# A change to a kernel

A Trainium2 kernel in Tile. Each change is traced through the code before it is run; then its result is given, and at the end why.

## The inputs

From the reference program:

~~~python
D_MODEL = 1024
BATCH = 1
SEQ = 256
DEPTH = 2
HEAD_DIM = 64
MOBA_HEADS = D_MODEL // (2 * HEAD_DIM)
NSA_HEADS = D_MODEL // (2 * HEAD_DIM)
NSA_KV_GROUPS = 2
NSA_HPG = NSA_HEADS // NSA_KV_GROUPS
MOBA_BLOCK = 256
MOBA_TOPK = 3
CMP_LEN = 32
CMP_STRIDE = 16
SLC_BLOCK = 64
SLC_TOPN = 16
WINDOW = 512
Q_CHUNK = 128
RMS_EPS = 1e-6
NEG = -1e9
FORCE_BONUS = 1e4
MOBA_W = MOBA_HEADS * HEAD_DIM
NSA_W = NSA_HEADS * HEAD_DIM
KV_W = NSA_KV_GROUPS * HEAD_DIM
SPLITS = [MOBA_W] * 4 + [NSA_W] + [KV_W] * 6 + [3 * NSA_HEADS] + [NSA_W]
D_IN = sum(SPLITS)
kernel_name = "hybrid_moba_nsa_sandwich_adaln"
_drawn_inputs = setup_inputs
def setup_inputs(seed: int = 0) -> dict:
    key = jax.random.key(seed)
    ks = jax.random.split(key, 16)
    L, D, dh = DEPTH, D_MODEL, HEAD_DIM
    nrm = lambda k, shape, s: jax.random.normal(k, shape, jnp.float32) * s
    return {
        "x": nrm(ks[0], (BATCH, SEQ, D), 1.0),
        "c": nrm(ks[1], (BATCH, D), 1.0),
        "w_ada": nrm(ks[2], (L, D, 3 * D), D ** -0.5),
        "b_ada": nrm(ks[3], (L, 3 * D), 0.01),
        "g_pre": 1.0 + nrm(ks[4], (L, D), 0.1),
        "g_post": 1.0 + nrm(ks[5], (L, D), 0.1),
        "w_in": nrm(ks[6], (L, D, D_IN), D ** -0.5),
        "w_out": nrm(ks[7], (L, D, D), D ** -0.5),
        "pe_k": nrm(ks[8], (L, CMP_LEN, dh), 0.1),
        "pe_v": nrm(ks[9], (L, CMP_LEN, dh), 0.1),
        "w_ck1": nrm(ks[10], (L, CMP_LEN * dh, dh), (CMP_LEN * dh) ** -0.5),
        "w_ck2": nrm(ks[11], (L, dh, dh), dh ** -0.5),
        "w_cv1": nrm(ks[12], (L, CMP_LEN * dh, dh), (CMP_LEN * dh) ** -0.5),
        "w_cv2": nrm(ks[13], (L, dh, dh), dh ** -0.5),
    }
def setup_inputs(seed=0):
    import zlib
    import numpy as np
    out = dict(_drawn_inputs(seed))
    spreads = {}
    factors = {'b_ada': 3.149, 'pe_k': 8.0}
    for name, (base, spread) in spreads.items():
        noise = np.random.default_rng([zlib.crc32(name.encode()), seed]).standard_normal(out[name].shape)
        drawn = base * np.exp(spread * noise) if base else spread * noise
        out[name] = __import__('jax').numpy.asarray(drawn.astype(out[name].dtype))
    for name, factor in factors.items():
        out[name] = (out[name] * factor).astype(out[name].dtype)
    return out
~~~

## The kernel

This version passes the check below.

~~~python
import numpy as np
import concourse.bacc as bacc
import concourse.bass as bass
import concourse.tile as tile
from concourse import mybir
from concourse.bass_utils import run_bass_kernel_spmd
from concourse.masks import make_identity
F32 = mybir.dt.float32
F32R = mybir.dt.float32r
BF16 = mybir.dt.bfloat16
AF = mybir.ActivationFunctionType
OP = mybir.AluOpType
AX = mybir.AxisListType
PSUM = bass.MemoryType.PSUM
P = 128
S = 256
D = 1024
NT = S // P
KK = D // P
HD = 64
NH = 8
NG = 2
NBLK = 4
T_PAD = 16
CMP_LEN = 32
CMP_STRIDE = 16
NEG = -1e9
EPS = 1e-6
SLOPES = [2.0 ** (-(h + 1)) for h in range(NH)]
O_QM, O_KM, O_VM, O_ZM = 0, 512, 1024, 1536
O_QN = 2048
O_KC, O_VC, O_KS, O_VS, O_KW, O_VW = 2560, 2688, 2816, 2944, 3072, 3200
O_GL = 3328
O_ZN = 3352
D_IN = 3864
UNIT = 1024
STAGES = [(0, 1), (1, 1), (2, 2), (4, 2), (6, 2)]
HIGH_ENGINE = (1, 2, 2, 1, 1)
ON_VECTOR = (0, 0, 2, 2)
ADA_AT = [((1, 1), 2, 3), ((0, 0, 2, 2), 2, 3), ((6, 6), 6, 6), ((2, 5), 5, 6)]
WARM = (1, 13, 6)
PLAN = """
0zn1 0cmp0 0cmp1 0vm0 0nsa0 0nsa3 0km0 0km1 0nsa2 0nsa1 0zm0 0wo0 0gate0 0qm0 0gate1 0gate2
0qm1 0moba1 0next0 0next1:p 0moba0:s 0zm1:d 0next2 0moba2 0moba3:v 0next3 0wo1 0next4 0out0
0post0 1h0 0out1 0post1 1V00:d 1h1 1V10 0na 1A0 1V01:d 1C:d 1V11 1A1 1K:d 1Q0 1Q1 1cmp0
1cmp1 1zn1 1nsa2 1zn0 1nsa0:s 1qm0 1nsa1:t 1qm1 1gate0 1km1:d 1km0 1zm0 1nsa3:v 1moba0:tv
1moba1:tv 1gate1 1zm1 1moba2 1moba3:s 1gate2 1wo0 1wo1 1out0 1post0 1out1 1post1
""".split()
NAMES = ["x", "c", "w_ada", "b_ada", "g_pre", "g_post", "w_in", "w_out",
         "pe_k", "pe_v", "w_ck1", "w_ck2", "w_cv1", "w_cv2"]
class Trunk:
    def __init__(self, tc, ins, out):
        self.tc = tc
        self.nc = tc.nc
        self.I = ins
        self.out = out
        self.depth = ins["w_ada"].shape[0]
        self.n = 0
        self.how = ""
        self.used = set()
        self.parts, self.pv, self.z = {}, {}, [None, None]
    def pool(self, name, bufs=1, **kw):
        return self.stack.enter_context(self.tc.tile_pool(name=name, bufs=bufs, **kw))
    def nm(self, base):
        self.n += 1
        return f"{base}_{self.n}"
    def tl(self, pool, shape, tag, dtype=F32, bufs=None):
        kw = {} if bufs is None else {"bufs": bufs}
        return pool.tile(shape, dtype, name=self.nm(tag), tag=tag, **kw)
    def constants(self):
        nc = self.nc
        cp = self.cp
        self.ident = cp.tile([P, P], F32, name="ident")
        make_identity(nc, self.ident)
        self.ones = cp.tile([P, 32], F32, name="ones")
        nc.vector.memset(self.ones, 1.0)
        self.half = cp.tile([P, 1], F32, name="half")
        nc.gpsimd.memset(self.half, -0.5)
        self.csz = cp.tile([P, KK, 32], F32, name="csz")
        nc.vector.memset(self.csz, 0.0)
    def tables(self):
        nc = self.nc
        cp = self.cp
        dist = self.tl(self.wp, [P, S], "S")
        nc.gpsimd.iota(dist, pattern=[[1, S]], base=-P, channel_multiplier=-1,
                       allow_small_or_imprecise_dtypes=True)
        self.bias = cp.tile([P, NH, S], BF16, name="bias")
        for h in range(NH):
            nc.vector.tensor_scalar_mul(self.bias[:, h, :], dist, SLOPES[h])
        nc.gpsimd.affine_select(
            out=self.bias[:, :, P:], in_=self.bias[:, :, P:],
            pattern=[[0, NH], [-1, P]], compare_op=OP.is_ge, fill=NEG,
            base=0, channel_multiplier=1)
        cd = self.tl(self.wp, [P, NT, T_PAD], "S")
        nc.gpsimd.iota(cd, pattern=[[-P, NT], [CMP_STRIDE, T_PAD]], base=CMP_LEN - 1,
                       channel_multiplier=-1, allow_small_or_imprecise_dtypes=True)
        self.cbias = cp.tile([P, NT, NH, T_PAD], F32, name="cbias")
        for h in range(NH):
            nc.vector.tensor_scalar_mul(self.cbias[:, :, h, :], cd, SLOPES[h])
        for qt in range(NT):
            nc.gpsimd.affine_select(
                out=self.cbias[:, qt], in_=self.cbias[:, qt],
                pattern=[[0, NH], [-CMP_STRIDE, T_PAD]], compare_op=OP.is_ge, fill=NEG,
                base=P * qt - (CMP_LEN - 1), channel_multiplier=1)
        self.valid = cp.tile([P, NT, NH], F32, name="valid")
        nc.vector.memset(self.valid, 1.0)
        nc.gpsimd.affine_select(
            out=self.valid, in_=self.valid, pattern=[[P, NT], [0, NH]],
            compare_op=OP.is_ge, fill=0.0, base=-(CMP_LEN - 1), channel_multiplier=1)
        self.hmask = cp.tile([P, NH], F32, name="hmask")
        nc.vector.memset(self.hmask, 1.0)
        nc.gpsimd.affine_select(
            out=self.hmask, in_=self.hmask, pattern=[[-T_PAD, NH]],
            compare_op=OP.is_ge, fill=0.0, base=0, channel_multiplier=1)
        nc.gpsimd.affine_select(
            out=self.hmask, in_=self.hmask, pattern=[[T_PAD, NH]],
            compare_op=OP.is_ge, fill=0.0, base=T_PAD - 1, channel_multiplier=-1)
        self.kbd = cp.tile([P, NG, 2 * T_PAD], F32, name="kbd")
        nc.vector.memset(self.kbd, 0.0)
    def load_x_c(self):
        nc = self.nc
        self.c8 = self.cp.tile([KK, P], F32, name="c8")
        nc.sync.dma_start(self.c8, self.I["c"][0].rearrange("(k p) -> k p", p=P))
        self.x = []
        for t in range(NT):
            xt = self.cp.tile([P, D], F32, name=f"x{t}")
            nc.sync.dma_start(xt, self.I["x"][0, t * P:(t + 1) * P, :])
            self.x.append(xt)
    def silu_c(self):
        nc = self.nc
        pc = self.tl(self.ps, [P, 512], "tr", bufs=2)
        nc.tensor.transpose(pc[:, :KK], self.c8, self.ident[:KK, :KK])
        th = self.cp.tile([P, KK], F32, name="cth")
        nc.scalar.activation(th, pc[:, :KK], AF.Tanh, scale=0.5)
        self.cs = self.cp.tile([P, KK], F32, name="cs")
        nc.vector.scalar_tensor_tensor(out=self.cs, in0=th, scalar=1.0, in1=pc[:, :KK],
                                       op0=OP.add, op1=OP.mult)
        nc.vector.tensor_scalar_mul(self.cs, self.cs, 0.5)
        nc.vector.tensor_copy(self.csz[:, :, 0], self.cs)
    def load_mod_rows(self, l):
        self.rows = self.tl(self.mp, [40, P], "modrows")
        for n, a, b in (("b_ada", 0, 24), ("g_pre", 24, 32), ("g_post", 32, 40)):
            self.nc.sync.dma_start(self.rows[a:b, :],
                                   self.I[n][l].rearrange("(k p) -> k p", p=P))
    def mod_rows(self, bank=("tr", 2)):
        nc = self.nc
        pt = self.tl(self.ps, [P, 512], bank[0], bufs=bank[1])
        nc.tensor.transpose(pt[:, :40], self.rows, self.ident[:40, :40])
        mc = self.tl(self.mp, [P, 40], "modb", bufs=2)
        nc.vector.tensor_copy(mc, pt[:, :40])
        nc.vector.tensor_scalar_add(mc[:, 8:16], mc[:, 8:16], 1.0)
        self.mb = mc
        self.mod = self.tl(self.mp, [P, 24], "mod", bufs=2)
    def ada_loads(self, l, spec, slots=None):
        wv = self.I["w_ada"][l].rearrange("(k p) c -> p k c", p=P)
        nk = UNIT // (spec[0][2] * P)
        units = []
        for u in range(KK // nk):
            for part, k0, n in spec:
                if slots:
                    raw = slots[len(units)].rearrange("p (k c) -> p k c", k=nk)
                else:
                    raw = self.tl(self.rp, [P, nk, n * P], "raw")
                c0 = part * D + k0 * P
                self.nc.sync.dma_start(raw, wv[:, u * nk:(u + 1) * nk, c0:c0 + n * P])
                units.append(raw)
        return units
    def ada_on_pe(self, pm, spec, i, raw, done=0):
        n = spec[0][2]
        nk = UNIT // (n * P)
        turns = 4 // (n * len(spec))
        first = done // len(spec) * nk
        u, part = divmod(i, len(spec))
        for j in range(nk):
            k = u * nk + j
            for c in range(n):
                r = part * n + c if turns == 1 else part + 2 * (k % 2)
                self.nc.tensor.matmul(pm[32 * r:32 * r + 32, :P], self.csz[:, k, :],
                                      raw[:, j, c * P:(c + 1) * P],
                                      start=first <= k < first + turns,
                                      stop=k >= KK - turns and not done)
    def ada_on_dve(self, spec, units):
        nc = self.nc
        w = spec[0][2] * P
        nk = UNIT // w
        acc = self.tl(self.wp, [P, 512], "acc", bufs=2)
        for i, raw in enumerate(units):
            out = acc[:, (i % len(spec)) * w:(i % len(spec) + 1) * w]
            for j in range(nk):
                k = (i // len(spec)) * nk + j
                if k == 0:
                    nc.vector.tensor_scalar_mul(out, raw[:, j], self.cs[:, k:k + 1])
                else:
                    nc.vector.scalar_tensor_tensor(
                        out=out, in0=raw[:, j], scalar=self.cs[:, k:k + 1], in1=out,
                        op0=OP.mult, op1=OP.add)
        return acc
    def ada_sum(self, pm, acc, start=True):
        for j in range(4):
            self.nc.tensor.matmul(pm[32 * j:32 * j + 32, :P], self.ones,
                                  acc[:, j * P:(j + 1) * P], start=start, stop=True)
    def ada_rows(self, pm):
        ev = self.tl(self.wp, [P, P], "accr", bufs=2)
        self.nc.scalar.copy(ev, pm[:, :P])
        return ev
    def ada_cols(self, spec, ev):
        nc = self.nc
        pc = self.tl(self.ps, [P, 512], "tr", bufs=2)
        nc.tensor.transpose(pc[:, :P], ev, self.ident)
        cols = pc[:, :P].rearrange("p (j r) -> p j r", r=32)[:, :, 0]
        part, k0, n = spec[0]
        parts = len(spec)
        box = (slice(None), slice(part, part + parts), slice(k0, k0 + n))
        m = self.mod.rearrange("p (a k) -> p a k", k=KK)[box]
        at = lambda c: cols[:, c:c + parts * n].rearrange("p (a k) -> p a k", k=n)
        nc.vector.tensor_add(m, at(0), self.mb[:, :24].rearrange("p (a k) -> p a k", k=KK)[box])
        if n * parts < 4:
            nc.vector.tensor_add(m, m, at(2))
        for part, k0, n in spec:
            if part:
                c = part * 8 + k0
                gc = 24 + 8 * (part - 1) + k0
                nc.vector.tensor_mul(self.mod[:, c:c + n], self.mod[:, c:c + n],
                                     self.mb[:, gc:gc + n])
    def ada(self, l, spec, on_pe):
        units = self.ada_loads(l, spec)
        pm = self.tl(self.ps, [P, 512], "tr", bufs=2)
        if on_pe:
            for i, raw in enumerate(units):
                self.ada_on_pe(pm, spec, i, raw)
        else:
            self.ada_sum(pm, self.ada_on_dve(spec, units))
        self.ada_cols(spec, self.ada_rows(pm))
    def warm(self, n):
        pw = self.tl(self.ps, [P, 512], "av", bufs=1)
        for _ in range(n):
            self.nc.tensor.matmul(pw[:, :P], self.ident, self.ident, start=True, stop=True)
    def gate_rows(self):
        nc = self.nc
        pt = self.tl(self.ps, [P, 512], "tr", bufs=2)
        nc.tensor.transpose(pt[:KK, :P], self.mod[:, 16:24], self.ident)
        row = self.tl(self.mp, [KK, P], "grow")
        nc.scalar.copy(row, pt[:KK, :P])
        dr = self.dp.tile([KK, P], F32, name=self.nm("gdram"), tag="gdram")
        nc.sync.dma_start(dr, row)
        G = self.tl(self.mp, [P, D], "modG")
        nc.sync.dma_start(G, dr.rearrange("k p -> (k p)").unsqueeze(0).broadcast_to([P, D]))
        return G
    def rstd(self, a, b):
        nc = self.nc
        r = self.tl(self.sp, [P, 1], "rstd")
        nc.vector.scalar_tensor_tensor(out=r, in0=a, scalar=EPS, in1=b,
                                       op0=OP.add, op1=OP.add)
        nc.gpsimd.tensor_tensor(r, r, self.half, op=OP.pow)
        return r
    def square(self, junk, src, ssq):
        self.nc.scalar.activation(junk, src, AF.Square, scale=D ** -0.5, accum_out=ssq)
    def xhat_square(self, t, pool, tag):
        h = self.tl(pool, [P, D], tag)
        ssq = self.tl(self.sp, [P, 2], "ssq")
        for half in range(2):
            cs = slice(half * 512, (half + 1) * 512)
            self.square(h[:, cs], self.x[t][:, cs], ssq[:, half:half + 1])
        return h, ssq
    def xhat_scale(self, t, h, r):
        for half in range(2):
            cs = slice(half * 512, (half + 1) * 512)
            self.nc.vector.tensor_scalar_mul(h[:, cs], self.x[t][:, cs], r)
        return h
    def hnorm(self, t):
        nc = self.nc
        xh, ssq = self.xhat_square(t, self.tp, "wide")
        self.xhat_scale(t, xh, self.rstd(ssq[:, 0:1], ssq[:, 1:2]))
        hT = self.tl(self.tp, [P, KK, P], "wide")
        ts = slice(t * P, (t + 1) * P)
        for q in range(2):
            pt = self.tl(self.ps, [P, 512], "tr", bufs=2)
            ks = slice(q * 4, q * 4 + 4)
            for j in range(4):
                k = q * 4 + j
                nc.tensor.transpose(pt[:, j * P:(j + 1) * P], xh[:, k * P:(k + 1) * P], self.ident)
            for j in range(4):
                k = q * 4 + j
                src = pt[:, j * P:(j + 1) * P]
                if j % 2:
                    nc.scalar.activation(hT[:, k], src, AF.Identity, bias=self.mod[:, k:k + 1],
                                         scale=self.mod[:, 8 + k:9 + k])
                else:
                    nc.vector.tensor_scalar(hT[:, k], src, self.mod[:, 8 + k:9 + k],
                                            self.mod[:, k:k + 1], op0=OP.mult, op1=OP.add)
            nc.scalar.copy(self.hH[:, ks, ts], hT[:, ks])
            nc.vector.tensor_sub(self.hL[:, ks, ts], hT[:, ks], self.hH[:, ks, ts].bitcast(F32))
    def load(self, pieces, nk, n):
        raw = self.tl(self.rp, [P, UNIT], "raw")
        rv = raw[:, :nk * n].rearrange("p (k c) -> p k c", k=nk)
        o = 0
        for src in pieces:
            w = src.shape[-1]
            self.nc.sync.dma_start(rv[:, :, o:o + w], src)
            o += w
        return raw, nk, n
    def split_hi(self, unit, tags=None, eng=None):
        raw, nk, n = unit
        hi = self.tl(self.mp if tags else self.hp, [P, UNIT], tags[0] if tags else "hi", F32R)
        if eng == 1 or eng is None and "d" not in self.how:
            self.nc.scalar.copy(hi[:, :nk * n], raw[:, :nk * n])
        else:
            self.nc.vector.tensor_copy(hi[:, :nk * n], raw[:, :nk * n])
        return hi
    def split_lo(self, unit, hi, tags=None):
        raw, nk, n = unit
        lo = self.tl(self.mp if tags else self.hp, [P, UNIT], tags[1] if tags else "lo", F32R)
        self.nc.vector.tensor_sub(lo[:, :nk * n], raw[:, :nk * n], hi[:, :nk * n].bitcast(F32))
        return (hi[:, :nk * n].rearrange("p (k c) -> p k c", k=nk),
                lo[:, :nk * n].rearrange("p (k c) -> p k c", k=nk))
    def split(self, unit, tags=None):
        return self.split_lo(unit, self.split_hi(unit, tags), tags)
    def load_split(self, pieces, nk, n, tags=None):
        return self.split(self.load(pieces, nk, n), tags)
    def weights(self, w, cols, tags=()):
        n = sum(b - a for a, b in cols)
        step = UNIT // n
        wv = w.rearrange("(k p) c -> p k c", p=P)
        parts = []
        for k0 in range(0, KK, step):
            nk = min(step, KK - k0)
            hv, lv = self.load_split([wv[:, k0:k0 + nk, a:b] for a, b in cols], nk, n,
                                     tags[k0 // step] if k0 // step < len(tags) else None)
            parts += [(hv[:, j], lv[:, j]) for j in range(nk)]
        return parts
    def mm3(self, out, aH, aL, bH, bL, first, last):
        nc = self.nc
        nc.tensor.matmul(out, aL, bH, start=first, stop=False)
        nc.tensor.matmul(out, aH, bL, start=False, stop=False)
        nc.tensor.matmul(out, aH, bH, start=False, stop=last)
    def tok_mm(self, t, parts, evac):
        n = parts[0][0].shape[-1]
        pj = self.tl(self.ps, [P, 512], "pj", bufs=3)
        ts = slice(t * P, (t + 1) * P)
        for k in range(KK):
            hv, lv = parts[k]
            self.mm3(pj[:, :n], self.hH[:, k, ts], self.hL[:, k, ts], hv, lv, k == 0, k == KK - 1)
        evac(t, pj[:, :n])
    def col_chunk(self, l, cols, evac, t=None):
        if t in (None, 0):
            self.chunk = (self.weights(self.I["w_in"][l], cols),
                          self.tl(self.ps, [P, 512], "pj", bufs=3))
        parts, pj = self.chunk
        lo, hi = (0, S) if t is None else (t * P, (t + 1) * P)
        for b in range(2):
            bs = slice(b * P, (b + 1) * P)
            for k in range(KK):
                hv, lv = parts[k]
                self.mm3(pj[:, b * S + lo:b * S + hi], hv[:, bs], lv[:, bs],
                         self.hH[:, k, lo:hi], self.hL[:, k, lo:hi], k == 0, k == KK - 1)
        if hi == S:
            evac(pj)
    def compress_in(self, l, pj):
        nc = self.nc
        pe = self.tl(self.mp, [2 * 16, P], "pe")
        for i, n in enumerate(("pe_k", "pe_v")):
            nc.sync.dma_start(pe[16 * i:16 * i + 16, :],
                              self.I[n][l].rearrange("(m r) d -> m (r d)", r=2))
        ppe = self.tl(self.ps, [P, 512], "tr", bufs=2)
        nc.tensor.transpose(ppe[:, :32], pe, self.ident[:32, :32])
        R = self.cmpR = self.tl(self.mp, [P, 2, 8, 34], "cmpR")
        for i in range(2):
            src = pj[:, i * S:(i + 1) * S].rearrange("p (a m r) -> p a m r", m=8, r=2)
            for g in range(NG):
                for r in range(2):
                    o = R[r * HD:(r + 1) * HD, i, :, g * 16:(g + 1) * 16].rearrange("p m a -> p a m")
                    s = src[g * HD:(g + 1) * HD, :, :, r]
                    if (g + r) % 2:
                        nc.scalar.copy(o, s)
                    else:
                        nc.vector.tensor_copy(o, s)
            nc.vector.tensor_copy(R[:, i, :, 32:34].rearrange("p m c -> p c m"),
                                  ppe[:, i * 16:i * 16 + 16].rearrange("p (c m) -> p c m", c=2))
    def compress_out(self, l):
        nc = self.nc
        sp = self.sp
        R = self.cmpR
        w1v = []
        for n in ("w_ck1", "w_cv1"):
            w1 = self.tl(self.rp, [P, 16, HD], "raw")
            nc.sync.dma_start(w1, self.I[n][l].rearrange("(m p) c -> p m c", p=P))
            w1v.append(w1)
        w2 = self.tl(self.mp, [P, P], "w2")
        nc.sync.dma_start(w2[0:HD, 0:HD], self.I["w_ck2"][l])
        nc.sync.dma_start(w2[0:HD, HD:P], self.I["w_ck2"][l])
        nc.sync.dma_start(w2[HD:P, 0:HD], self.I["w_cv2"][l])
        ph = self.tl(self.ps, [P, 512], "sc", bufs=2)
        for m in range(16):
            for i in range(2):
                nc.tensor.matmul(ph[i * HD:(i + 1) * HD, :33], w1v[i][:, m, :],
                                 R[:, i, m % 8, m // 8:m // 8 + 33],
                                 start=(m == 0), stop=(m == 15))
        hid = self.tl(sp, [P, 32], "hid", bufs=1)
        pb = self.tl(sp, [P, 1], "pbias", bufs=1)
        nc.vector.tensor_copy(pb, ph[:, 32:33])
        nc.vector.tensor_scalar_add(hid, ph[:, :32], pb)
        u = self.tl(sp, [P, 32], "gu", bufs=1)
        nc.vector.tensor_mul(u, hid, hid)
        nc.vector.tensor_scalar(u, u, 0.044715, 1.0, op0=OP.mult, op1=OP.add)
        nc.vector.tensor_mul(u, u, hid)
        nc.scalar.activation(u, u, AF.Tanh, scale=0.7978845608028654)
        nc.vector.tensor_scalar(u, u, 1.0, 0.5, op0=OP.add, op1=OP.mult)
        gel = self.tl(sp, [P, NG, 16], "gelu", bufs=1)
        nc.vector.tensor_mul(gel.rearrange("p g t -> p (g t)"), u, hid)
        grep = self.tl(sp, [P, NG, 4, 16], "gelr", bufs=1)
        for g in range(NG):
            nc.vector.tensor_copy(grep[HD:P, g], gel[HD:P, g:g + 1, :].broadcast_to([HD, 4, 16]))
        pk = self.tl(self.ps, [P, 512], "tr", bufs=2)
        nc.tensor.matmul(pk[:, :32], w2[0:HD, :], gel[0:HD].rearrange("p g t -> p (g t)"),
                         start=True, stop=True)
        nc.vector.tensor_copy(self.kbd[0:HD, :, 0:16],
                              pk[0:HD, :32].rearrange("p (g t) -> p g t", g=NG))
        nc.vector.tensor_copy(self.kbd[HD:P, :, 16:32],
                              pk[HD:P, :32].rearrange("p (g t) -> p g t", g=NG))
        pv = self.tl(self.ps, [P, 512], "tr", bufs=2)
        nc.tensor.matmul(pv[:, :HD], grep[HD:P].rearrange("p g j t -> p (g j t)"),
                         w2[HD:P, 0:HD], start=True, stop=True)
        self.vx = self.tl(self.mp, [P, NH, HD], "vx")
        nc.vector.tensor_tensor(
            self.vx, pv[:, :HD].unsqueeze(1).broadcast_to([P, NH, HD]),
            self.hmask.unsqueeze(2).broadcast_to([P, NH, HD]), op=OP.mult)
    def cmp_attn(self):
        nc = self.nc
        pt = self.tl(self.ps, [P, 512], "tr", bufs=2)
        for b in range(NBLK):
            nc.tensor.matmul(pt[b * 32:b * 32 + 32, :S], self.kbd[:, b // 2, :],
                             self.qn[:, b, :], start=True, stop=True)
        st = self.tl(self.wp, [P, 512], "S")
        nc.scalar.copy(st[:, :S], pt[:, :S])
        sc = self.tl(self.ps, [P, 512], "sc", bufs=2)
        for qt in range(NT):
            nc.tensor.transpose(sc[:, qt * P:(qt + 1) * P], st[:, qt * P:(qt + 1) * P], self.ident)
        n = NT * NH
        s = self.tl(self.wp, [P, n, T_PAD], "S")
        sv = s.rearrange("p n t -> p (n t)")
        nc.vector.tensor_add(sv, sc[:, :n * T_PAD], self.cbias.rearrange("p q h t -> p (q h t)"))
        mx = self.tl(self.sp, [P, n], "cmx", bufs=1)
        nc.vector.tensor_reduce(mx, s, axis=AX.X, op=OP.max)
        nc.vector.tensor_tensor(s, s, mx.unsqueeze(2).broadcast_to([P, n, T_PAD]), op=OP.subtract)
        nc.scalar.activation(sv, sv, AF.Exp)
        sm = self.tl(self.sp, [P, n], "csm", bufs=1)
        nc.vector.tensor_reduce(sm, s, axis=AX.X, op=OP.add)
        nc.vector.reciprocal(sm, sm)
        nc.vector.tensor_mul(sm, sm, self.valid.rearrange("p q h -> p (q h)"))
        nc.vector.tensor_mul(sm.rearrange("p (q h) -> p q h", q=NT),
                             sm.rearrange("p (q h) -> p q h", q=NT),
                             self.gate.rearrange("p q (h i) -> p q h i", i=3)[:, :, :, 0])
        nc.vector.tensor_mul(s, s, sm.unsqueeze(2).broadcast_to([P, n, T_PAD]))
        pt = self.tl(self.ps, [P, 512], "tr", bufs=2)
        for qt in range(NT):
            nc.tensor.transpose(pt[:, qt * P:(qt + 1) * P],
                                sv[:, qt * P:(qt + 1) * P], self.ident)
        self.pct = self.tl(self.mp, [P, S], "pct")
        nc.scalar.copy(self.pct, pt[:, :S])
    def softmax(self, sc, h, spans, w):
        nc = self.nc
        n = len(spans)
        s = self.tl(self.wp, [P, 512], "S")
        mn = self.tl(self.sp, [P, n], "mn")
        sm = self.tl(self.sp, [P, n], "sm")
        for i, (a, b) in enumerate(spans):
            nc.vector.tensor_tensor_reduce(
                out=s[:, a:b], in0=sc[:, a:b], in1=self.bias[:, h, S - (b - a):S],
                scale=-1.0, scalar=3.0e38, op0=OP.add, op1=OP.min, accum_out=mn[:, i:i + 1])
            nc.scalar.activation(s[:, a:b], s[:, a:b], AF.Exp, bias=mn[:, i:i + 1], scale=-1.0,
                                 accum_out=sm[:, i:i + 1])
        nc.vector.reciprocal(sm, sm)
        if w is not None:
            nc.vector.tensor_mul(sm, sm, w)
        for i, (a, b) in enumerate(spans):
            if b - a > P and "v" not in self.how or "s" in self.how:
                nc.scalar.activation(s[:, a:b], s[:, a:b], AF.Copy, scale=sm[:, i:i + 1])
            else:
                nc.vector.tensor_scalar_mul(s[:, a:b], s[:, a:b], sm[:, i:i + 1])
        return s
    def transposed(self, blocks, alt):
        nc = self.nc
        pt = self.tl(self.ps, [P, 512], "tr", bufs=2)
        for i, blk in enumerate(blocks):
            nc.tensor.transpose(pt[:, i * P:(i + 1) * P], blk, self.ident)
        ps = self.tl(self.pp, [P, 3 * P], "PT")
        if alt and "t" in self.how:
            nc.vector.tensor_copy(ps, pt[:, :3 * P])
        else:
            nc.scalar.copy(ps, pt[:, :3 * P])
        return ps
    def nsa_block(self, b):
        nc = self.nc
        g = b // 2
        av = self.tl(self.ps, [P, 512], "av", bufs=1)
        pts = []
        for j in range(2):
            h = 2 * b + j
            s01 = []
            for qt in range(NT):
                nk = (qt + 1) * P
                sc = self.tl(self.ps, [P, 512], "sc", bufs=2)
                o = sc[:, :2 * nk].rearrange("p (i k) -> p i k", i=2)
                q = self.qs[j][:, b, qt * P:(qt + 1) * P]
                nc.tensor.matmul(o, q, self.kL[:, g, :, :nk], start=True, stop=False)
                nc.tensor.matmul(o, q, self.kH[:, g, :, :nk], start=False, stop=True)
                s01.append(self.softmax(sc, h, [(0, nk), (nk, 2 * nk)],
                                        self.gate[:, qt, 3 * h + 1:3 * h + 3]))
            pts.append([self.transposed([s01[0][:, i * P:(i + 1) * P],
                                         s01[1][:, i * S:i * S + P],
                                         s01[1][:, i * S + P:(i + 1) * S]], i)
                        for i in range(2)])
        for j in range(2):
            h = 2 * b + j
            nc.tensor.matmul(av[j * HD:(j + 1) * HD, :S], self.vx[:, h, :], self.pct,
                             start=True, stop=False)
        for i in range(2):
            for j in range(2):
                o = av[j * HD:(j + 1) * HD, :]
                vc = slice(i * P + g * HD, i * P + (g + 1) * HD)
                nc.tensor.matmul(o[:, :S], self.vsw[:, 0, vc], pts[j][i][:, :S],
                                 start=False, stop=False)
                nc.tensor.matmul(o[:, P:S], self.vsw[:, 1, vc], pts[j][i][:, S:],
                                 start=False, stop=(i == 1))
        self.gate_out(av, 4 + b)
    def moba_block(self, b):
        nc = self.nc
        av = self.tl(self.ps, [P, 512], "av", bufs=1)
        pts = []
        for j in range(2):
            rows = slice(j * HD, (j + 1) * HD)
            sc = self.tl(self.ps, [P, 512], "sc", bufs=2)
            nc.tensor.matmul(sc[:, 0:P], self.qm[rows, b, 0:P], self.km[rows, b, 0:P],
                             start=True, stop=True)
            nc.tensor.matmul(sc[:, P:3 * P], self.qm[rows, b, P:S], self.km[rows, b, :],
                             start=True, stop=True)
            s = self.softmax(sc, 2 * b + j, [(0, P), (P, 3 * P)], None)
            pts.append(self.transposed([s[:, i * P:(i + 1) * P] for i in range(3)], j))
        for kt in range(2):
            for j in range(2):
                h = 2 * b + j
                o = av[j * HD:(j + 1) * HD, :]
                vc = slice(h * HD, (h + 1) * HD)
                if kt == 0:
                    nc.tensor.matmul(o[:, :S], self.vm[:, 0, vc], pts[j][:, :S],
                                     start=True, stop=False)
                else:
                    nc.tensor.matmul(o[:, P:S], self.vm[:, 1, vc], pts[j][:, S:],
                                     start=False, stop=True)
        self.gate_out(av, b)
    def gate_out(self, av, blk):
        nc = self.nc
        y = self.tl(self.mp, [P, S], "ytmp", bufs=1)
        nc.vector.scalar_tensor_tensor(out=y, in0=av[:, :S], scalar=0.5,
                                       in1=self.z[blk // 4][:, blk % 4, :],
                                       op0=OP.mult, op1=OP.mult)
        nc.scalar.copy(self.yH[:, blk, :], y)
        nc.vector.tensor_sub(self.yL[:, blk, :], y, self.yH[:, blk, :].bitcast(F32))
    def out_weights(self, l, i):
        w = self.I["w_out"][l].rearrange("(k p) c -> p k c", p=P)
        k0 = (4, 0)[i]
        for c in range(4):
            hv, lv = self.load_split([w[:, k0:k0 + 4, c * 256:c * 256 + 256]], 4, 256)
            for j in range(4):
                self.parts[c, k0 + j] = (hv[:, j], lv[:, j])
    def out_mm(self, t):
        ts = slice(t * P, (t + 1) * P)
        ks = ((4, 5, 6, 7), (0, 1, 2, 3))
        if t:
            cuts = [(0, 512), (512, 768), (768, D)]
            order = [(i, k4) for i in range(len(cuts)) for k4 in ks]
        else:
            cuts = [(0, 512), (512, D)]
            order = [(i, k4) for k4 in ks for i in range(len(cuts))]
        pos = [self.tl(self.ps, [P, 512], tag, bufs=n)
               for tag, n in (("pj", 3), ("pj", 3), ("sc", 2))[:len(cuts)]]
        for i, k4 in order:
            a, b = cuts[i]
            for c in range(a // 256, b // 256):
                for k in k4:
                    hv, lv = self.parts[c, k]
                    self.mm3(pos[i][:, c * 256 - a:c * 256 - a + 256], self.yH[:, k, ts],
                             self.yL[:, k, ts], hv, lv, k == 4 and c * 256 == a,
                             k == 3 and c * 256 + 256 == b)
        return [(slice(a, b), po[:, :b - a]) for (a, b), po in zip(cuts, pos)]
    def post(self, l, t, pos, G):
        nc = self.nc
        ts = slice(t * P, (t + 1) * P)
        y = self.tl(self.tp, [P, D], "wide")
        part = None
        for i, (cs, po) in enumerate(pos):
            ssq = self.tl(self.sp, [P, 1], f"ssq{i}")
            junk = self.tl(self.wp, [P, 512], "S")
            self.square(junk[:, :po.shape[-1]], po, ssq)
            if i == len(pos) - 1:
                r = self.rstd(part, ssq)
            elif i:
                nc.vector.tensor_add(part, part, ssq)
            else:
                part = ssq
            nc.vector.tensor_mul(y[:, cs], po, G[:, cs])
        for half in range(2):
            cs = slice(half * 512, (half + 1) * 512)
            nc.vector.scalar_tensor_tensor(out=self.x[t][:, cs], in0=y[:, cs], scalar=r,
                                           in1=self.x[t][:, cs], op0=OP.mult, op1=OP.add)
            if l == self.depth - 1:
                nc.sync.dma_start(self.out[0, ts, cs], self.x[t][:, cs])
    def ev_a(self, t, pj):
        nc = self.nc
        nc.scalar.copy(self.vsw[:, t], pj[:, :256])
        nc.scalar.activation(self.gate[:, t], pj[:, 256:280], AF.Tanh, scale=0.5)
        nc.vector.tensor_scalar(self.gate[:, t], self.gate[:, t], 1.0, 0.5,
                                op0=OP.add, op1=OP.mult)
    def ev_v(self, a, b):
        return lambda t, pj: self.nc.scalar.copy(self.vm[:, t, a:b], pj)
    def ev_k(self, pj):
        nc = self.nc
        self.kH = self.tl(self.tp, [P, NG, 2, S], "wide", F32R)
        self.kL = self.tl(self.tp, [P, NG, 2, S], "wide", F32R)
        v = pj.rearrange("p (i k) -> p i k", i=2)
        half = [slice(0, HD), slice(HD, P)]
        for g in range(NG):
            for r in (g, 1 - g):
                if r == g:
                    nc.scalar.copy(self.kH[half[r], g], v[half[g]])
                else:
                    nc.vector.tensor_copy(self.kH[half[r], g], v[half[g]])
        for g in range(NG):
            for r in range(2):
                nc.vector.tensor_sub(self.kL[half[r], g], v[half[g]],
                                     self.kH[half[g], g].bitcast(F32))
    def ev_qn(self, i):
        nc = self.nc
        def f(pj):
            v = pj.rearrange("p (b q) -> p b q", b=2)
            bs = slice(2 * i, 2 * i + 2)
            half = [slice(0, HD), slice(HD, P)]
            for j in range(2):
                nc.scalar.activation(self.qs[j][half[j], bs], v[half[j]], AF.Copy, scale=0.125)
            for j in range(2):
                nc.vector.scalar_tensor_tensor(
                    out=self.qs[j][half[1 - j], bs], in0=v[half[j]], scalar=0.125,
                    in1=self.qs[j][half[j], bs].bitcast(F32), op0=OP.mult, op1=OP.subtract)
            nc.scalar.activation(self.qn[:, bs], v, AF.Copy, scale=0.125)
        return f
    def ev_q(self, dst, i, scale=0.125):
        return lambda pj: self.nc.scalar.activation(
            dst[:, 2 * i:2 * i + 2].rearrange("p b q -> p (b q)"), pj, AF.Copy, scale=scale)
    def ev_z(self, side, i):
        nc = self.nc
        def f(pj):
            o = self.z[side][:, 2 * i:2 * i + 2].rearrange("p b q -> p (b q)")
            nc.scalar.activation(o, pj, AF.Tanh, scale=0.5)
            nc.vector.scalar_tensor_tensor(out=o, in0=o, scalar=1.0, in1=pj,
                                           op0=OP.add, op1=OP.mult)
        return f
    def start_layer(self):
        self.hH = self.tl(self.mp, [P, KK, S], "hH", F32R)
        self.hL = self.tl(self.mp, [P, KK, S], "hL", F32R)
        self.vsw = self.tl(self.mp, [P, NT, 256], "vsw")
        self.gate = self.tl(self.mp, [P, NT, 24], "gate")
    def alloc_q(self):
        self.qn = self.tl(self.mp, [P, NBLK, S], "modG")
        self.qs = [self.tl(self.mp, [P, NBLK, S], f"qs{j}", F32R) for j in range(2)]
    COLS_A = [(O_VS, O_VS + 128), (O_VW, O_GL + 24)]
    VM0 = 232
    COLS_A0 = COLS_A + [(O_VM, O_VM + VM0)]
    COLS_C = [(O_KC, O_KC + 256)]
    COLS_K = [(O_KS, O_KS + 128), (O_KW, O_KW + 128)]
    def first_layer_start(self):
        nc = self.nc
        l = 0
        wv = self.I["w_in"][l].rearrange("(k p) c -> p k c", p=P)
        tags = [("qm", 1), ("km", 1), ("qs0", 1), ("qs1", 1), ("yH", 2), ("yL", 2)]
        tags += tags
        spec = [[(0, k, n), (1, k, n)] for k, n in STAGES]
        def loads(s):
            k, n = STAGES[s]
            slots = []
            while len(slots) < 2 * n:
                tag, m = tags.pop(0)
                t = self.tl(self.mp, [P, m, UNIT], tag)
                slots += [t[:, i] for i in range(m)]
            ada = self.ada_loads(l, spec[s], slots)
            ks = slice(k, k + n)
            cols = [self.COLS_A0, [(O_KC, O_KS + 128), (O_KW, O_KW + 128)],
                    [(O_QN, O_QN + 512)], [(O_ZN, O_ZN + 256)]]
            return ada, [self.load([wv[:, ks, a:b] for a, b in c], n, sum(b - a for a, b in c))
                         for c in cols]
        self.load_mod_rows(0)
        ua, uw = loads(0)
        self.warm(WARM[0])
        self.silu_c()
        self.warm(WARM[1])
        xT = [self.tl(self.tp, [P, 4, S], "wide") for _ in range(2)]
        sq = [self.xhat_square(t, self.mp, ("z", "modG")[t]) for t in range(NT)]
        xh = [self.xhat_scale(t, h, self.rstd(ssq[:, 0:1], ssq[:, 1:2]))
              for t, (h, ssq) in enumerate(sq)]
        self.start_layer()
        pm = self.tl(self.ps, [P, 512], "av", bufs=1)
        def xt(t, q):
            pt = self.tl(self.ps, [P, 512], "tr", bufs=2)
            for j in range(4):
                k = q * 4 + j
                nc.tensor.transpose(pt[:, j * P:(j + 1) * P], xh[t][:, k * P:(k + 1) * P],
                                    self.ident)
            o = xT[q][:, :, t * P:(t + 1) * P]
            pv = pt.rearrange("p (j c) -> p j c", j=4)
            if q:
                nc.scalar.copy(o, pv)
            else:
                nc.vector.tensor_copy(o, pv)
        xt(0, 0)
        self.ada_on_pe(pm, spec[0], 0, ua[0])
        xt(1, 0)
        self.mod_rows(("pj", 3))
        for i in range(1, len(ua)):
            self.ada_on_pe(pm, spec[0], i, ua[i])
        self.ada_cols(spec[0], self.ada_rows(pm))
        self.warm(WARM[2])
        pA = [self.tl(self.ps, [P, 512], "pj", bufs=3) for _ in range(2)]
        pC = self.tl(self.ps, [P, 512], "pj", bufs=3)
        pK = self.tl(self.ps, [P, 512], "sc", bufs=2)
        pQ = [self.tl(self.ps, [P, 512], "sc", bufs=2), self.tl(self.ps, [P, 512], "av", bufs=1)]
        def project_tok(ks, w):
            for n, (h, v) in enumerate(((self.hH, w[0]), (self.hL, w[0]), (self.hH, w[1]))):
                for t in range(NT):
                    for j, k in enumerate(ks):
                        nc.tensor.matmul(pA[t], h[:, k, t * P:(t + 1) * P], v[:, j],
                                         start=(k == 0 and n == 0), stop=(k == KK - 1 and n == 2))
        def project_cols(ks, w, b):
            dst = banks[b // 2]
            w = w[1 + b // 4]
            bs = slice(b % 4 * P, (b % 4 + 1) * P)
            for j, k in enumerate(ks):
                self.mm3(dst[:, (b % 2) * S:(b % 2 + 1) * S], w[0][:, j, bs],
                         w[1][:, j, bs], self.hH[:, k], self.hL[:, k],
                         k == 0 and b % 2 == 0, k == KK - 1 and b % 2 == 1)
        for s, (k0, n) in enumerate(STAGES):
            ks = range(k0, k0 + n)
            kc = slice(k0, k0 + n)
            hT = self.tl(self.wp, [P, n, S], "S")
            for j, k in enumerate(ks):
                nc.vector.tensor_scalar(hT[:, j], xT[k // 4][:, k % 4], self.mod[:, 8 + k:9 + k],
                                        self.mod[:, k:k + 1], op0=OP.mult, op1=OP.add)
            hi = self.split_hi(uw[0], None, HIGH_ENGINE[s])
            nc.scalar.copy(self.hH[:, kc], hT)
            nc.vector.tensor_sub(self.hL[:, kc], hT, self.hH[:, kc].bitcast(F32))
            w = [self.split_lo(uw[0], hi)] + [self.split(u) for u in uw[1:]]
            if s + 1 < len(STAGES):
                ua, uw = loads(s + 1)
                on_dve = ON_VECTOR[s]
                if on_dve:
                    acc = self.ada_on_dve(spec[s + 1], ua[:on_dve])
            project_tok(ks, w[0])
            if s == 0:
                xt(0, 1)
                xt(1, 1)
                banks = [pC, pK] + pQ + [self.tl(self.ps, [P, 512], "tr", bufs=2)]
            for b in range(10):
                if s + 1 < len(STAGES):
                    if b == 0:
                        pm = self.tl(self.ps, [P, 512], "tr", bufs=2)
                    for i in range(on_dve, len(ua)):
                        if ADA_AT[s][0][i - on_dve] == b:
                            self.ada_on_pe(pm, spec[s + 1], i, ua[i], on_dve)
                    if ADA_AT[s][1] == b:
                        if on_dve:
                            self.ada_sum(pm, acc, False)
                        ev = self.ada_rows(pm)
                    if ADA_AT[s][2] == b:
                        self.ada_cols(spec[s + 1], ev)
                project_cols(ks, w, b)
        return pA, pC, pK, pQ, banks[4]
    def first_layer_rest(self, pA, pC, pK, pQ, pZ):
        nc = self.nc
        self.tables()
        for t in range(NT):
            self.ev_a(t, pA[t][:, :280])
            nc.scalar.copy(self.vm[:, t, :self.VM0], pA[t][:, 280:])
        self.ev_k(pK)
        self.compress_in(0, pC)
        self.alloc_q()
        for i in range(2):
            self.ev_qn(i)(pQ[i])
        self.first("zn", 0)
        self.z[1] = self.tl(self.mp, [P, 4, S], "z")
        self.ev_z(1, 0)(pZ)
    def chunk_qm(self, l, i):
        self.col_chunk(l, [(O_QM + 256 * i, O_QM + 256 * i + 256)], self.ev_q(self.qm, i))
    def chunk_km(self, l, i):
        self.col_chunk(l, [(O_KM + 256 * i, O_KM + 256 * i + 256)], self.ev_q(self.km, i, 1.0))
    def chunk_z(self, l, side, i):
        o = (O_ZM, O_ZN)[side] + 256 * i
        self.col_chunk(l, [(o, o + 256)], self.ev_z(side, i))
    def vm_parts(self, l, a, b):
        return self.weights(self.I["w_in"][l], [(O_VM + a, O_VM + b)])
    def first(self, name, l):
        fresh = (name, l) not in self.used
        self.used.add((name, l))
        return fresh
    def step(self, token):
        l, (name, _, how) = int(token[0]), token[1:].partition(":")
        kind, i = name.rstrip("0123456789"), name.lstrip("abcdefghijklmnopqrstuvwxyzACKQV")
        i = int(i or 0)
        self.how = how
        if kind == "zn":
            if self.first("zn", l):
                self.z[1] = self.tl(self.mp, [P, 4, S], "z")
            self.chunk_z(l, 1, i)
        elif kind == "zm":
            if self.first("zm", l):
                self.z[0] = self.tl(self.mp, [P, 4, S], "z")
            self.chunk_z(l, 0, i)
        elif kind == "vm":
            p = self.vm_parts(l, self.VM0, 512)
            for t in range(NT):
                self.tok_mm(t, p, self.ev_v(self.VM0, 512))
        elif kind in ("qm", "km"):
            if self.first("qm", l):
                self.qm = self.tl(self.mp, [P, NBLK, S], "qm")
                self.km = self.tl(self.mp, [P, NBLK, S], "km")
            (self.chunk_qm if kind == "qm" else self.chunk_km)(l, i)
        elif kind == "cmp":
            (self.cmp_attn if i else lambda: self.compress_out(l))()
        elif kind in ("nsa", "moba"):
            if self.first("y", l):
                self.yH = self.tl(self.mp, [P, KK, S], "yH", F32R)
                self.yL = self.tl(self.mp, [P, KK, S], "yL", F32R)
            (self.nsa_block if kind == "nsa" else self.moba_block)(i)
        elif kind == "gate":
            if i < 2:
                self.ada(l, [(2, 4 * i, 4)], "p" in how)
            else:
                self.G = self.gate_rows()
        elif kind == "next":
            if i == 0:
                self.load_mod_rows(l + 1)
                self.mod_rows()
            else:
                self.ada(l + 1, [((i - 1) // 2, 4 * ((i - 1) % 2), 4)], "p" in how)
        elif kind == "wo":
            self.out_weights(l, i)
        elif kind == "na":
            self.next_a = self.weights(self.I["w_in"][l + 1], self.COLS_A,
                                       (("qm", "km"), ("qs0", "qs1")))
        elif kind == "out":
            self.pos = self.out_mm(i)
        elif kind == "post":
            self.post(l, i, self.pos, self.G)
        elif kind == "h":
            if i == 0:
                self.start_layer()
            self.hnorm(i)
        elif kind == "A":
            self.tok_mm(i, self.next_a, self.ev_a)
        elif kind == "V":
            i, t = divmod(i, 10)
            if self.first("vm", l):
                self.vm = self.tl(self.mp, [P, NT, 512], "vm")
            if t == 0:
                self.pv[i] = self.vm_parts(l, 256 * i, 256 * i + 256)
            self.tok_mm(t, self.pv[i], self.ev_v(256 * i, 256 * i + 256))
        elif kind == "C":
            self.col_chunk(l, self.COLS_C, lambda pj: self.compress_in(l, pj),
                           i if name[1:] else None)
        elif kind == "K":
            self.col_chunk(l, self.COLS_K, self.ev_k)
        elif kind == "Q":
            if self.first("qs", l):
                self.alloc_q()
            self.col_chunk(l, [(O_QN + 256 * i, O_QN + 256 * i + 256)], self.ev_qn(i))
    def run(self):
        from contextlib import ExitStack
        with ExitStack() as self.stack:
            self.cp = self.pool("const")
            self.rp = self.pool("raw", bufs=8)
            self.hp = self.pool("split", bufs=8)
            self.mp = self.pool("main", bufs=1)
            self.tp = self.pool("wide", bufs=2)
            self.wp = self.pool("work", bufs=3)
            self.pp = self.pool("probT", bufs=3)
            self.sp = self.pool("small", bufs=4)
            self.dp = self.pool("dram", bufs=2, space=bass.MemoryType.DRAM)
            self.ps = self.pool("psum", bufs=1, space=PSUM)
            self.constants()
            self.load_x_c()
            self.vm = self.tl(self.mp, [P, NT, 512], "vm")
            with self.tc.manual_schedule():
                started = self.first_layer_start()
            self.first_layer_rest(*started)
            for token in PLAN:
                self.step(token)
def kernel(**inputs):
    nc = bacc.Bacc("TRN2", target_bir_lowering=False, num_devices=1)
    arrays, aps = {}, {}
    for name in NAMES:
        a = np.ascontiguousarray(inputs[name])
        key = f"in_{name}_dram"
        arrays[key] = a
        aps[name] = nc.dram_tensor(key, a.shape, mybir.dt.from_np(a.dtype),
                                   kind="ExternalInput").ap()
    out = nc.dram_tensor("out_0_dram", tuple(inputs["x"].shape), F32,
                         kind="ExternalOutput").ap()
    with tile.TileContext(nc) as tc:
        Trunk(tc, aps, out).run()
    r = run_bass_kernel_spmd(nc, [arrays], core_ids=[0])
    return r.results[0]["out_0_dram"]
~~~

## The check

Each version is built for the chip and then run in the instruction-level simulator with its race detector on. The run must end, and the outputs must be finite and agree with the reference within bounds. A version can fail by a data race, a semaphore race, a deadlock, NaN or inf, wrong values, a read of memory that it has not written, or a refusal by the build. The simulator fills memory that was never written with NaN and refuses most reads of bytes that still belong to an earlier tile. Tile gives a tile its slot at its first write; tiles of one tag take their slots in the order in which the code first writes them, while other ready work may be reordered; a deadlock over slots is found when the kernel is built. The race detector takes semaphore waits and drains, with what follows from them, as order. Queue order serves between TensorE's matmuls and transposes, except in the row-tile case below; on another engine it does not order a compute instruction's write after an earlier compute instruction's read, whatever the distance. It also counts as data races, when nothing orders them, two engines on one PSUM bank and 32-partition quadrant, reads included; two matmuls from different row tiles of one tiling mode into one bank and quadrant; and two Pool instructions in which different Q7 cores both read or both write the same 16 partitions, the cores being counted from each operand's start partition. A wait on an engine's compute instruction covers its earlier compute instructions. Most reads of SBUF or PSUM bytes last written under another tensor's name are refused, padding included.

## Change 1, to the kernel above

~~~diff
--- before.py
+++ after.py
@@ -510,18 +510,19 @@
                                          s01[1][:, i * S:i * S + P],
                                          s01[1][:, i * S + P:(i + 1) * S]], i)
                         for i in range(2)])
-        for j in range(2):
-            h = 2 * b + j
-            nc.tensor.matmul(av[j * HD:(j + 1) * HD, :S], self.vx[:, h, :], self.pct,
-                             start=True, stop=False)
-        for i in range(2):
+        with self.tc.tile_critical():
             for j in range(2):
-                o = av[j * HD:(j + 1) * HD, :]
-                vc = slice(i * P + g * HD, i * P + (g + 1) * HD)
-                nc.tensor.matmul(o[:, :S], self.vsw[:, 0, vc], pts[j][i][:, :S],
-                                 start=False, stop=False)
-                nc.tensor.matmul(o[:, P:S], self.vsw[:, 1, vc], pts[j][i][:, S:],
-                                 start=False, stop=(i == 1))
+                h = 2 * b + j
+                nc.tensor.matmul(av[j * HD:(j + 1) * HD, :S], self.vx[:, h, :], self.pct,
+                                 start=True, stop=False)
+            for i in range(2):
+                for kt in range(2):
+                    for j in range(2):
+                        o = av[j * HD:(j + 1) * HD, :]
+                        vc = slice(i * P + g * HD, i * P + (g + 1) * HD)
+                        nc.tensor.matmul(o[:, kt * P:S], self.vsw[:, kt, vc],
+                                         pts[j][i][:, kt * S:S + kt * P],
+                                         start=False, stop=(i == 1 and kt == 1))
         self.gate_out(av, 4 + b)
     def moba_block(self, b):
         nc = self.nc
@@ -536,17 +537,18 @@
                              start=True, stop=True)
             s = self.softmax(sc, 2 * b + j, [(0, P), (P, 3 * P)], None)
             pts.append(self.transposed([s[:, i * P:(i + 1) * P] for i in range(3)], j))
-        for kt in range(2):
-            for j in range(2):
-                h = 2 * b + j
-                o = av[j * HD:(j + 1) * HD, :]
-                vc = slice(h * HD, (h + 1) * HD)
-                if kt == 0:
-                    nc.tensor.matmul(o[:, :S], self.vm[:, 0, vc], pts[j][:, :S],
-                                     start=True, stop=False)
-                else:
-                    nc.tensor.matmul(o[:, P:S], self.vm[:, 1, vc], pts[j][:, S:],
-                                     start=False, stop=True)
+        with self.tc.tile_critical():
+            for kt in range(2):
+                for j in range(2):
+                    h = 2 * b + j
+                    o = av[j * HD:(j + 1) * HD, :]
+                    vc = slice(h * HD, (h + 1) * HD)
+                    if kt == 0:
+                        nc.tensor.matmul(o[:, :S], self.vm[:, 0, vc], pts[j][:, :S],
+                                         start=True, stop=False)
+                    else:
+                        nc.tensor.matmul(o[:, P:S], self.vm[:, 1, vc], pts[j][:, S:],
+                                         start=False, stop=True)
         self.gate_out(av, b)
     def gate_out(self, av, blk):
         nc = self.nc
@@ -874,12 +876,12 @@
         from contextlib import ExitStack
         with ExitStack() as self.stack:
             self.cp = self.pool("const")
-            self.rp = self.pool("raw", bufs=8)
+            self.rp = self.pool("raw", bufs=6)
             self.hp = self.pool("split", bufs=8)
             self.mp = self.pool("main", bufs=1)
             self.tp = self.pool("wide", bufs=2)
-            self.wp = self.pool("work", bufs=3)
-            self.pp = self.pool("probT", bufs=3)
+            self.wp = self.pool("work", bufs=5)
+            self.pp = self.pool("probT", bufs=4)
             self.sp = self.pool("small", bufs=4)
             self.dp = self.pool("dram", bufs=2, space=bass.MemoryType.DRAM)
             self.ps = self.pool("psum", bufs=1, space=PSUM)
~~~

### Trace

1. The hunks, in order.
   - `nsa_block`: the `av` matmuls go inside `self.tc.tile_critical()`. The inner pair of calls becomes a `kt` loop outside `j`, with slices computed from `kt`. Touched: PSUM tag `av` (1 slot), `self.vx`, `self.pct`, `self.vsw`, and four `PT` tiles.
   - `moba_block`: the `kt`/`j` loops go inside a critical section with the same text. Touched: `av`, `self.vm`, two `PT` tiles.
   - `run`: pool `raw` 8 to 6, `work` 3 to 5, `probT` 3 to 4.

2. Slices of the new `nsa_block` loop.
   - At `kt=0`, `o[:, kt * P:S]` is columns 0..255 and `pts[j][i][:, kt * S:S + kt * P]` is 0..255. The left operand is `vsw[:, 0, vc]`, 128 by 64.
   - At `kt=1`, the output is 128..255 and the moving operand is 256..383, both 128 wide, with `vsw[:, 1, vc]`.
   - `vc` at `g=1, i=1` is 192..255 of 256. `PT` is `[P, 3 * P]`, so 384 is its end.
   - The eight products are the removed ones. Closed by the arithmetic.

3. Does the new order harm accumulation?
   - `start=True` is given once per `j`, by the `vx` matmul. `j=0` writes partitions 0..63 and `j=1` writes 64..127.
   - The Trainium skill, in its page on PSUM, says such a matmul clears bits over the bank in the quadrants it writes. Here those are quadrants 0-1 and 2-3, so neither clears the other.
   - Its 256 columns all have their bits set afterwards, so every later call adds. The order for `j=0` is vx, (i0,kt0), (i0,kt1), (i1,kt0), (i1,kt1), as before the change. `j=1` is only interleaved differently.
   - The last `stop` falls at `i=1, kt=1` for each `j`, where before it fell on the same call. Closed.

4. Are two row tiles in use in one bank? `vx`, `vsw`, `vm`, `pct` and `PT` all start at partition 0 and span 128, so every matmul uses the full rows. The two `j` values are different column tiles on disjoint partitions. TensorE matmuls complete in program order by the Trainium skill's TensorE page. Nothing inside the section needs a semaphore.

5. What crosses the edge of a critical section?
   - Inputs: `PT` tiles written by `nc.scalar.copy(ps, ...)` or `nc.vector.tensor_copy`, `pct` by ScalarE, `vx` by VectorE, `vsw` and `vm` by ScalarE. All are written outside the section, in earlier text.
   - Output: `av`, read by `gate_out` after the section.
   - Only one engine works inside, and no tile is both produced by another engine and consumed inside. Scheduled as one unit, the section needs its outside waits before it and its completion after it. Both remain dependencies on tiles, which the scheduler tracks.
   - `av` gets its slot at the first matmul inside. Its earlier holder is freed by the previous block's `scalar_tensor_tensor` in `gate_out`, which needs nothing from this section.

6. Can the section's demand for all inputs at once deadlock on `PT`?
   - `nsa_block` traces four `transposed` calls (j 0,1 by i 0,1) before the section. With the old 3 slots, the fourth copy would wait for a reader of the first, and that reader now sits in a unit that waits for the fourth.
   - The new count is `self.pool("probT", bufs=4)`, and 4 tiles in 4 slots fit exactly.
   - First trip, `0nsa0`: slots 0..3 filled, section runs, all free. `0nsa3`: its first copy waits for the first section's end, which depends on `0nsa0`'s tiles and on tiles of earlier steps, so it proceeds.
   - A middle trip, `1nsa3` after `1nsa1`, is the same. A moba block holds 2. After `1moba3` nothing follows in the tag. Closed by that line.

7. The `tr` banks behind those copies: two slots, each freed by the copy into `PT`. If block b+1's transposes hold both while waiting for `PT`, does block b's section need a `tr` tile? It needs `pct` and `vx`, whose `tr` tiles are first written in `cmp1` and `cmp0`, earlier in the same tag. No cycle.

8. The sharpest place in `PLAN` is `1zm0 ... 1nsa3:v`.
   - `self.z[0]` and `self.z[1]` share tag `z` in `main` with one slot. `1zm0` first writes `z[0]`, which waits for the release of `z[1]`. That release needs the `gate_out` of `1nsa3`, later in the text, so `1nsa3`, its section included, must run ahead of `ev_z` of `1zm0`.
   - Does the section prevent this? It is atomic for scheduling. Its inputs are `PT`, `pct`, `vx` and `vsw`, and none comes from `1zm0`.
   - `1zm0` holds a `pj` bank and `1nsa3` takes only `sc`, `tr` and `av`. Its `S` and `PT` tiles come from `1nsa1` or earlier in tag order. Slots are available, so the path stays open, provided the critical section does not wait for all earlier text. The described unit behaviour does not make it do so.

9. Order of `av` users against `z` elsewhere. Layer 0 runs nsa0, nsa3, nsa2, nsa1 with `z[1]` complete after `0zn1`, then `0zm0`. `0moba0` and `0moba1` use blocks 0 and 1, written by `0zm0`. `0zm1` precedes `0moba2`. In layer 1, `1nsa2` uses block 2 from `1zn1` and `1nsa0` uses block 0 from `1zn0`. No `gate_out` holding `av` waits on something behind a later `av` user.

10. `raw` at 6 slots. Tiles that one group needs together:
   - `ada_loads` with n=4: `nk=2`, 4 units.
   - `out_weights`: 4, each split as loaded.
   - `weights` of width 256: 2. Of width 280: step 3, so 3.
   - `compress_out`: 2.
   - `first_layer_start`: `self.load` 4 times a stage, while the ada data go to `slots` in `main`. Stage s+1 loads follow the splits of stage s in the manual order: stage 0 takes slots 0..3, stage 1 takes 4, 5, 0, 1 after `split_lo` has read 0 and 1. The last stage has the same shape.
   The largest group is 4.

11. Can six `raw` slots fill with tiles waiting on later ones? After `0wo1` all 8 `hi` and 8 `lo` are held until `0out1`. `1V00` and `1V10` load 2+2 and `na` 3, and these may sit unsplit in `raw`. `0out0`, `0out1`, `0next4` and `1h0` use raws that come earlier in the tag, or none. `0out1` then frees `hi`, and the splits proceed. `na`'s two `main` tag pairs wait for layer 0's `qm`, `km`, `qs` readers, all earlier. Closed.

12. `work` at 5 slots. `acc` and `accr` carry `bufs=2` themselves, so only `S` grows: 2 tiles of 2048 B, +4096. `PT` adds 1536 and `raw` drops 2 * 4096 = 8192. The net is -2560 B per partition, and PSUM is unchanged. Every `S` view read is written under its own tile: spans 0..2*nk in nsa and 0..383 in moba cover the transposed blocks.

13. For `qt=0` in nsa, `s01[0]` block 1 is columns 128..255, the second span's 128..255 of nk=128. The indices are untouched by the diff and `softmax` writes both spans.

14. Weighing. The arithmetic, flags, bits, row tiles, slots and space all close. The riskiest access is the atomic section of `1nsa3` over four `PT` tiles while `1zm0` waits on `z`. It is closed by `self.pool("probT", bufs=4)` and by the section's inputs being independent of `z`. What remains is a critical section handled more strictly than described, which would show as a deadlock in the build. The forecast is a pass.

Verdict before the run: it passes the check (chance of passing: 84 in 100).

### Result

The version passed the check.

## Why change 1 passed

A near version deadlocked:

~~~text
DeadlockException: Deadlock detected!
Tile PT_202_1229 (needed by I-1230, InstTensorCopy from kernel.py::490) is waiting for a slot of tag 'PT' of pool 'probT' (bufs=3); all of that tag's slots are held by PT_188_1183, PT_190_1189, PT_200_1223.
Tile tr_215_1282 (needed by I-1283, InstMatmult from kernel.py::485) is waiting for a slot of tag 'tr' of pool 'psum' (bufs=2); all of that tag's slots are held by tr_201_1225, tr_213_1276.
Tile sc_251_1485 (needed by I-1486, InstMatmult from kernel.py::505) is waiting for a slot of tag 'sc' of pool 'psum' (bufs=2); all of that tag's slots are held by sc_221_1302, sc_247_1471.
[cut]
~~~

From that version to this one:

~~~diff
--- before.py
+++ after.py
@@ -877,10 +877,10 @@
         with ExitStack() as self.stack:
             self.cp = self.pool("const")
-            self.rp = self.pool("raw", bufs=8)
+            self.rp = self.pool("raw", bufs=6)
             self.hp = self.pool("split", bufs=8)
             self.mp = self.pool("main", bufs=1)
             self.tp = self.pool("wide", bufs=2)
-            self.wp = self.pool("work", bufs=3)
-            self.pp = self.pool("probT", bufs=3)
+            self.wp = self.pool("work", bufs=5)
+            self.pp = self.pool("probT", bufs=4)
             self.sp = self.pool("small", bufs=4)
             self.dp = self.pool("dram", bufs=2, space=bass.MemoryType.DRAM)
~~~

The critical section makes the `nsa_block` matmuls one scheduling unit, so all four tiles in `pts` must exist before any of them is read there. `transposed` is called for `i in range(2)` within `j in range(2)`, each call allocating one `"PT"` tile, so one block holds four. `self.pp = self.pool("probT", bufs=4)` gives exactly four slots.

The near version kept `bufs=3`. Its message says that `PT_202_1229` waits while `PT_188_1183`, `PT_190_1189` and `PT_200_1223` hold every slot. These are likely the first block's first three tiles. Their readers sit in the unit that needs the fourth, so none is released. The `tr` wait follows: `tr_201_1225` is likely the source of the blocked copy. The `sc` wait is likely queued up behind these.

The original kernel also had three slots. There the matmuls were separate: those on `pts[0][0]` could run and free a slot before the fourth copy. The need for simultaneous holding comes from the code and from Tile scheduling a critical section as a unit; the cycle comes from the message.

A `moba_block` holds only two tiles. The `raw` and `work` lines changed too, but the printed part of the message names neither pool. Whether `bufs=4` alone suffices was not run.

On a chip. No chip run of this version is shown, and a pass in the simulator leaves that open.

The trace in hindsight. Step 6 decided it: it counted four `PT` tiles against four slots and described the very cycle that the near version reports with three. No step that bears on the result is false; step 5 is wrong only for `0nsa0`, where the earlier holder of `av` is `pQ[1]` of the first layer, freed by the reads in `ev_qn` and not by a `gate_out`. The pass settles the doubt left in steps 8 and 14: the section of `1nsa3` did not deadlock with `z` allocated in `1zm0`. That part had rested on a guess about how strictly the section is scheduled. Step 12's sum recounts to 4096 + 1536 - 8192 = -2560 bytes per partition.

To carry over. When matmuls that read several tiles of one tag are put in a single critical section, count the tiles of that tag that must be live together before it starts, and check the tag's `bufs` is at least that number.
